# A change to a kernel

A Trainium2 kernel in raw Bass. Each change is traced through the code before it is run; then its result is given, and at the end why.

## The inputs

From the reference program:

~~~python
D_MODEL = 1024
BATCH = 1
SEQ = 512
DEPTH = 2
CHUNK = 64
Q_BLOCK = 128
EPS = 1e-6
D_PLE = 256
D_FF = 2816
A_HEADS = 8
A_KV_HEADS = 2
A_HEAD_DIM = 64
A_WINDOW = 128
A_WINDOW_CHUNKS = A_WINDOW // CHUNK
S5_CH = 256
S5_GROUP = 16
S5_GROUPS = S5_CH // S5_GROUP
S5_STATE = 64
C_HEADS = 8
C_HEAD_DIM = 64
C_Q_RANK = 256
C_KV_RANK = 128
IDX_HEADS = 4
IDX_DIM = 64
TOPK_MAX = 256
D_HEADS = 4
D_HEAD_DIM = 64
EV_WIDTHS = (A_HEADS * A_HEAD_DIM, A_KV_HEADS * A_HEAD_DIM, A_KV_HEADS * A_HEAD_DIM, S5_CH)
EV_IN = A_HEADS * A_HEAD_DIM + 2 * A_KV_HEADS * A_HEAD_DIM + S5_CH
EV_OUT = A_HEADS * A_HEAD_DIM + S5_CH
OD_WIDTHS = (C_Q_RANK, C_KV_RANK, IDX_DIM, IDX_HEADS,
             2 * D_HEADS * D_HEAD_DIM, 2 * D_HEADS * D_HEAD_DIM, 2 * D_HEADS * D_HEAD_DIM)
OD_IN = C_Q_RANK + C_KV_RANK + IDX_DIM + IDX_HEADS + 6 * D_HEADS * D_HEAD_DIM
OD_OUT = C_HEADS * C_HEAD_DIM + 2 * D_HEADS * D_HEAD_DIM
kernel_name = 'hybrid_streaming_encoder'
~~~

The reference program's inputs, by name, type and shape:

~~~text
x: float32 [1, 512, 1024]
p: float32 [2, 1, 512, 256]
norms: float32 [2, 4, 1024]
ffn_w_gate: float32 [2, 2, 1024, 2816]
ffn_w_up: float32 [2, 2, 1024, 2816]
ffn_w_down: float32 [2, 2, 2816, 1024]
ple_w_gate: float32 [2, 1024, 1024]
ple_w_proj: float32 [2, 256, 1024]
ev_w_in: float32 [1, 1024, 1024]
ev_w_out: float32 [1, 768, 1024]
a_sinks: float32 [1, 8]
s5_lam_re: float32 [1, 16, 64]
s5_lam_im: float32 [1, 16, 64]
s5_log_dt: float32 [1, 16]
s5_b_re: float32 [1, 16, 64, 16]
s5_b_im: float32 [1, 16, 64, 16]
s5_c_re: float32 [1, 16, 16, 64]
s5_c_im: float32 [1, 16, 16, 64]
s5_d: float32 [1, 16, 16]
s5_w_glu: float32 [1, 256, 256]
od_w_in: float32 [1, 1024, 1988]
od_w_out: float32 [1, 1024, 1024]
c_q_norm: float32 [1, 256]
c_kv_norm: float32 [1, 128]
c_w_uq: float32 [1, 256, 512]
c_w_uk: float32 [1, 128, 8, 64]
c_w_uv: float32 [1, 128, 8, 64]
c_w_qidx: float32 [1, 256, 256]
d_lam_q1: float32 [1, 64]
d_lam_k1: float32 [1, 64]
d_lam_q2: float32 [1, 64]
d_lam_k2: float32 [1, 64]
d_head_norm: float32 [1, 128]
final_norm: float32 [1024]
~~~

## The kernel

This version passes the check below. Parts that the changes do not touch are left out, as marked.

~~~python
from contextlib import ExitStack
import math
import concourse.bass as bass
from concourse import mybir
F32 = mybir.dt.float32
F32R = mybir.dt.float32r
I32 = mybir.dt.int32
ACT = mybir.ActivationFunctionType
ALU = mybir.AluOpType
AX_X = mybir.AxisListType.X
MULT, ADD, SUB = ALU.mult, ALU.add, ALU.subtract
P = 128
D = 1024
T = 512
FF = 2816
KD = D // P
NF = FF // P
BLOCKS = 8
SLOTS = 4
AHEAD = 2
EPS = 1e-6
GROUP = 4
QB = 128
NQ = T // QB
CH = 64
HD = 64
SCALE = HD ** -0.5
HEADS = 8
MASKED = -1e30
LOWEST = -3e38
# ... lines 31 to 33 left out
NORMS = 9
S5_G, S5_P, S5_N = 16, 16, 64
S5_J = S5_G // 2
S5_L = 8
# ... lines 38 to 43 stand in the diff
           FFN_UP + FFN_DOWN, OD_IN, OD_OUT, FFN_UP + FFN_DOWN, len(PLE_ORDER))
STARTS = tuple(sum(LENGTHS[:i]) for i in range(len(LENGTHS) + 1))
CHUNKS = STARTS[-1]
# ... lines 47 to 49 left out
IDX = 4
# ... lines 51 to 64 left out
SELECTS = {4: 1, 6: 1, 7: 5, 8: 5, 9: 4, 10: 4, 11: 4, 12: 3, 13: 4, 14: 1}
GROUP_SELECTS = {12: 2, 13: 2, 14: 2, 15: 2, 16: 2, 17: 2, 18: 1, 19: 1, 20: 1, 21: 1, 22: 1, 23: 1, 24: 1,
                 25: 1, 26: 1, 27: 1}
STEPS = ROUNDS + 2
# ... lines 69 to 89 left out
def encoder(nc, A, out):
    with ExitStack() as ctx:
        def sb(name, shape, dt=F32):
            where = nc.sbuf_base
            return ctx.enter_context(nc.sbuf_tensor(name, shape, dt)), where
        def sem(name):
            return ctx.enter_context(nc.semaphore(name))
        h, _ = sb("h", [P, KD, T])
        x_hi, at_x = sb("x_hi", [P, KD, T], F32R)
        x_lo, at_x_lo = sb("x_lo", [P, KD, T], F32R)
        act_hi, at_hi = sb("act_hi", [P, NF * T], F32R)
        act_lo, at_lo = sb("act_lo", [P, NF * T], F32R)
        raw, _ = sb("raw", [P, SLOTS, BLOCKS, P])
        w_hi, _ = sb("w_hi", [P, SLOTS, BLOCKS, P], F32R)
        w_lo, _ = sb("w_lo", [P, SLOTS, BLOCKS, P], F32R)
# ... lines 105 to 113 stand in the diff
        gains, _ = sb("gains", [P, NORMS, KD])
        eps, _ = sb("eps", [P, 1])
        s5_par, _ = sb("s5_par", [P, 3, S5_J])
        sc, _ = sb("sc", [P, 40, S5_J])
        stat, _ = sb("stat", [P, 8, 16])
        job, at_job = sb("job", [P, 4, 64])
        params, _ = sb("params", [P, 16])
        tile_bytes = T * 4
        def over(name, shape, where, dt=F32):
            return nc.alloc_sbuf_tensor_at(name, shape, dt, offset=where)
# ... lines 124 to 195 left out
        lam_prod = over("lam_prod", [P, 2, HD], at_lo + 4 * tile_bytes)
        o_d = over("o_d", [P, 4, T], at_hi + 4 * tile_bytes)
        unused = over("unused", [P, 4, T], at_lo + 4 * tile_bytes)
        q_t = over("q_t", [P, 4, T], at_x)
        k_t = over("k_t", [P, 4, T], at_x + 8192)
# ... lines 201 to 206 stand in the diff
        result = over("result", [P, KD, T], free_lo)
        first_sq = over("first_sq", [P, KD, T], free_lo)
        ps = ctx.enter_context(nc.psum_tensor("ps", [P, 8, T], F32))
        scratch_u = nc.dram_tensor("scratch_u", [S5_G * S5_P, S5_L, S5_C], F32).ap()
        scratch_y = nc.dram_tensor("scratch_y", [S5_G * S5_P, S5_L, S5_C], F32).ap()
        raw_loaded = [sem(f"raw_loaded{i}") for i in range(SLOTS)]
        hi_ready = sem("hi_ready")
        split_ready = sem("split_ready")
        chunk_used = sem("chunk_used")
# ... lines 216 to 223 left out
        sum_step = sem("sum_step")
# ... lines 225 to 227 left out
        rstd_ready = sem("rstd_ready")
# ... lines 229 to 236 left out
        x_free = sem("x_free")
        stored = sem("stored")
# ... lines 239 to 247 stand in the diff
        tab_taps = sem("tab_taps")
        tab_zero = sem("tab_zero")
# ... lines 250 to 271 left out
        def slot_of(first, j):
            return (first + j) % SLOTS
        def turn_of(first, j, i=0):
            return i + (first + j) // SLOTS
        def split_hi(act, first, j, i=0):
            if isinstance(i, int) and first + 4 * i + j >= CHUNKS:
                return
            slot = slot_of(first, j)
            act.wait_ge(raw_loaded[slot], turn_of(first, j, i) * 16 + 16)
            if not isinstance(i, int) or first + 4 * i + j >= SLOTS:
                act.wait_ge(chunk_used, i * 4 + (first + j - SLOTS + 1))
            act.activation(w_hi[:, slot], raw[:, slot], ACT.Copy).then_inc(hi_ready, 1)
        def split_lo(dve, first, j, i=0):
            if isinstance(i, int) and first + 4 * i + j >= CHUNKS:
                return
            slot = slot_of(first, j)
# ... lines 288 to 293 stand in the diff
            return KD * (n - 1) + k + 1
        AFTER = 8
# ... lines 296 to 298 left out
        def gained_lo(dve, n, k):
# ... lines 300 to 302 left out
            dve.scalar_tensor_tensor(out=x_lo[:, k], in0=h[:, k], scalar=gains[:, n, k:k + 1],
                                     in1=x_hi[:, k].bitcast(F32), op0=MULT, op1=SUB)\
               .then_inc(x_lo_ready, 1)
        def reciprocal_root(dve, n):
            dve.wait_ge(std_ready, n + 1)
# ... lines 308 to 314 stand in the diff
            def up(i, b):
# ... lines 316 to 326 stand in the diff
            def two_tiles(i, peeled=False):
                split_lo(dve, first, AHEAD, i)
                split_lo(dve, first, AHEAD + 1, i)
                if peeled and n == 0:
                    split_lo(dve, first, AHEAD + 2, i)
                if peeled:
                    reciprocal_root(dve, n)
                gate(i, 0)
                if not peeled or n:
                    split_lo(dve, first, AHEAD + 2, i)
                up(i, 0)
                split_lo(dve, first, AHEAD + 3, i)
                gate(i, 1)
# ... lines 340 to 349 stand in the diff
                    dve.wait_ge(tile_done, 3 * (2 * q + group) + d + 1)
                else:
                    dve.wait_ge(chunk_used, first + steps * (group + 1))
                dve.scalar_tensor_tensor(out=h[:, k], in0=ps[:, (4, 0)[group] + d], scalar=scale,
                                         in1=h[:, k], op0=MULT, op1=ADD).then_inc(h_ready, 1)
# ... lines 355 to 369 stand in the diff
                split_lo(dve, first, AHEAD + steps + j)
                if j < GROUP:
                    update(j)
                    if j:
                        low(j - 1)
                elif j - GROUP < len(beside):
                    beside[j - GROUP](dve)
                if after and j == AFTER:
                    after(dve)
            for k in range(min(steps, GROUP), KD):
                update(k)
                low(k - 1)
            low(KD - 1)
        def embedding_lo(dve, layer):
            dve.wait_ge(p_hi_ready, layer + 1)
            dve.tensor_tensor(p_lo[:], p_raw[:], p_hi[:].bitcast(F32), SUB).then_inc(p_ready, 1)
        def ple_dve(dve, layer, n, first, last=False):
            def finish_halves(k):
                for half in range(2):
                    cols = slice(half * T // 2, (half + 1) * T // 2)
                    dve.wait_ge(ple_gate, KD * layer + k + 1 + half)
                    dve.tensor_tensor(t2[:, k % 2, cols], ps[:, 4 + k % GROUP, cols],
                                      t1[:, k % 2, cols], MULT).then_inc(ple_term, 1)
                    dve.wait_ge(ple_term, KD * layer + k + 1 + half)
# ... lines 394 to 401 left out
            for j, what in enumerate(PLE_ORDER):
                if what != "G1":
                    split_lo(dve, first, AHEAD + j)
                if what[0] == "G":
# ... lines 406 to 415 left out
                    if last and k == KD - 1:
                        for half in range(2):
                            cols = slice(half * T // 2, (half + 1) * T // 2)
# ... lines 419 to 527 left out
        LAM = 30
# ... lines 529 to 672 left out
        S5_EARLY = {0: s5_angles_dve, 2: s5_zero_order_dve, 3: s5_inputs_dve, 4: s5_powers_dve,
                    5: lambda dve: (s5_rotor_start_dve(dve), s5_rotor_dve(dve, 1)),
                    6: lambda dve: s5_rotor_dve(dve, 2), 7: lambda dve: s5_rotor_dve(dve, 4),
                    8: lambda dve: s5_rotor_dve(dve, 8), 9: lambda dve: s5_rotor_dve(dve, 16),
                    10: lambda dve: s5_rotor_dve(dve, 32)}
        S5_BESIDE = (lambda dve: s5_table_dve(dve, 0), lambda dve: s5_table_dve(dve, 1), lambda dve: s5_outputs_dve(dve, 0),
                     lambda dve: s5_outputs_dve(dve, 1))
# ... lines 680 to 701 left out
                dve.tensor_tensor(glu[:, t], glu[:, t], y_act[:, t], MULT).then_inc(s5["prod_done"], 1)
# ... lines 703 to 711 left out
        def od_dve(dve):
# ... lines 713 to 879 left out
            for j in range(OD_IN):
# ... lines 881 to 897 left out
                left = SELECTS.get(j, 0)
# ... lines 899 to 926 left out
            dve.wait_ge(split_ready, first + OD_IN + 4)
# ... lines 928 to 944 left out
        def _(dve):
            dve.wait_ge(gains_loaded, 16)
            for k in range(KD):
                gained_lo(dve, 0, k)
                if k == 0:
                    split_lo(dve, 0, 0)
# ... lines 951 to 968 stand in the diff
            dve.wait_ge(end["rstd"], 1)
            blocks = [P, NQ, QB]
            dve.tensor_tensor(t1[:, 0].rearrange("p (m q) -> p m q", m=NQ),
                              ident[:].unsqueeze(1).to_broadcast(blocks),
# ... lines 973 to 979 left out
        def _(sp):
            sp.dma_start(gains[:], A["gains"]).then_inc(gains_loaded, 16)
            for slot in range(SLOTS):
                sp.dma_start(raw[:, slot], A["weights"][slot]).then_inc(raw_loaded[slot], 16)
# ... lines 984 to 988 left out
            def load(place):
                sp.wait_ge(split_ready, place - SLOTS + 1)
# ... lines 991 to 1029 left out
            after = -(-STARTS[8] // SLOTS)
# ... lines 1031 to 1035 left out
            rows = out.rearrange("(k p) t -> p k t", p=P)
# ... lines 1037 to 1040 left out
            sp.dma_start(rows[:, 0:POOL_OUT], result[:, 0:POOL_OUT]).then_inc(stored, 16)
            sp.wait_ge(stored, 16 * KD // 2)
        def sum_squares(pool, n, between=None):
            done = sums_before(n)
            if n == 0:
                for k in range(1, KD):
                    pool.wait_ge(first_squared, k + 1)
                    if k > 1:
                        pool.wait_ge(sum_step, k - 1)
                    pool.tensor_tensor(sumsq[:], first_sq[:, 0] if k == 1 else sumsq[:],
                                       first_sq[:, k], ADD).then_inc(sum_step, 1)
                return
            for k in range(KD - 1 if n == NORMS - 1 else KD):
# ... lines 1054 to 1056 left out
                if k == 0:
                    pool.wait_ge(ssq_ready, n)
                    pool.tensor_tensor(sumsq[:], h[:, 0], h[:, 0], MULT).then_inc(sum_step, 1)
                    done += 1
                    continue
                pool.tensor_tensor(square[:, k % 2], h[:, k], h[:, k], MULT).then_inc(sum_step, 1)
                pool.wait_ge(sum_step, done + 1)
# ... lines 1064 to 1069 stand in the diff
                              (c0_im, "s5_c_im")):
                pool.dma_start(dst[:], A[name]).then_inc(tab_in, 16)
        def placed_zero(pool):
            pool.wait_ge(chunk_used, STARTS[0] + FFN_UP + NF // 2 + 6)
            pool.memset(placed[:], 0.0).then_inc(tab_zero, 1)
        def ev_pool(pool):
# ... lines 1076 to 1079 left out
            for m in range(NQ):
                if m == 2:
                    pool.wait_ge(chunk_used, STARTS[2])
                    pool.dma_start(w_glu[:], A["w_glu"]).then_inc(glu_loaded, 16)
                pool.wait_ge(ev["recip"], m + 1)
                pool.tensor_tensor(prob[m % 2][:], prob[m % 2][:],
                                   stat[:, 4 + m % 2, 0:HEADS].unsqueeze(2)
                                   .to_broadcast([P, HEADS, P]), MULT).then_inc(ev["normed"], 1)
        def load_embedding(pool, layer, segment):
            pool.wait_ge(chunk_used, STARTS[segment + 1] - NF // 2 + 3)
            pool.dma_start(p_raw[:], A["pT"][layer].rearrange("(k p) t -> p k t", p=P))\
                .then_inc(p_loaded, 16)
        def od_pool(pool):
# ... lines 1093 to 1115 left out
            def d_scale(i):
                pool.wait_ge(od_s["d_rstd"], 1)
                blocks = o_d[:, i].rearrange("p (m d) -> p m d", m=NQ)
                pool.tensor_tensor(blocks, blocks, stat[:, 5, NQ * i:NQ * i + NQ].unsqueeze(2)
                                   .to_broadcast([P, NQ, P]), MULT).then_inc(od_s["d_scaled"], 1)
# ... lines 1121 to 1129 left out
        def _(pool):
# ... lines 1131 to 1133 left out
            pool.memset(ident[:], 0.0).then_inc(const_ready, 1)
            pool.wait_ge(const_ready, 4)
            pool.affine_select(out=ident[:], in_=ident[:], compare_op=ALU.not_equal, fill=1.0,
# ... lines 1137 to 1153 stand in the diff
            for k in range(POOL_OUT):
                pool.tensor_scalar(result[:, k], h[:, k], gains[:, 8, k:k + 1], None, MULT)\
                    .then_inc(end["gained"], 1)
            pool.wait_ge(end["copied"], 1)
            pool.wait_ge(end["gained"], POOL_OUT)
# ... lines 1159 to 1161 left out
        def root(act, n):
            act.wait_ge(ssq_ready, n + 1)
            act.activation(std[:], ps[:, 3 if n in (3, 7) else 4], ACT.Sqrt, bias=eps[:, 0:1],
                           scale=1.0 / D).then_inc(std_ready, 1)
        def gained_hi(act, n, k):
            if n == 0:
                act.wait_ge(h_loaded[k // 2], 16)
            else:
                act.wait_ge(h_ready, tiles_before(n, k))
# ... lines 1171 to 1182 stand in the diff
                if split or not peeled:
                    split_hi(act, first, AHEAD, i)
                    split_hi(act, first, AHEAD + 1, i)
# ... lines 1186 to 1191 stand in the diff
                    split_hi(act, first, AHEAD + 2, i)
                product_hi(i * 2, 0)
# ... lines 1194 to 1212 stand in the diff
                split_hi(act, first, AHEAD + steps + j)
                if j < GROUP and n < NORMS - 1:
                    gained_hi(act, n, j)
                if after and j == at:
                    after(act)
            if then:
                then(act)
            if n < NORMS - 1:
                for k in range(min(steps, GROUP), KD):
                    gained_hi(act, n, k)
        def embedding_hi(act, layer):
            act.wait_ge(p_loaded, 16 * (layer + 1))
            act.activation(p_hi[:], p_raw[:], ACT.Copy).then_inc(p_hi_ready, 1)
        def ple_act(act, layer, n, first, last=False):
            for j, what in enumerate(PLE_ORDER):
                if what != "G1":
                    split_hi(act, first, AHEAD + j)
                if what[0] == "G":
# ... lines 1231 to 1238 left out
                    if last and k == KD - 1:
                        for half in range(2):
                            cols = slice(half * T // 2, (half + 1) * T // 2)
# ... lines 1242 to 1250 left out
        def s5_turned_act(act):
            for half in range(4):
                act.wait_ge(tab_pe, half + 1)
                dst = (w_re, w_im)[half // 2]
                act.activation(dst[:, 4 * (half % 2):4 * (half % 2) + 4],
                               ps[:, 4 + half].rearrange("p (j q) -> p j q", j=4), ACT.Copy)\
                   .then_inc(tab_act, 1)
        def s5_taps_act(act):
            act.wait_ge(tab_pe, 5)
            act.activation(taps[:], ps[0:S5_P, 4:8].rearrange("p b (g x) -> p (b g) x", g=4),
                           ACT.Copy).then_inc(tab_taps, 1)
# ... lines 1262 to 1317 left out
            def gate(t):
                act.wait_ge(s5["glu_done"], t + 1)
                if t == 0:
                    act.wait_ge(y_moved, 32)
                act.activation(glu[:, t], ps[:, t], ACT.Sigmoid).then_inc(s5["gate_ready"], 1)
# ... lines 1323 to 1459 left out
        def _(act):
# ... lines 1461 to 1471 left out
            for k in range(KD):
                act.activation(first_sq[:, k], h[:, k], ACT.Square).then_inc(first_squared, 1)
                if k in (0, 3, 7):
                    split_hi(act, STARTS[0], 1 + k // 3)
            act.wait_ge(const_ready, 5)
            ffn_up_act(act, 0, 0, STARTS[0], split=False)
            def angles(act):
# ... lines 1479 to 1496 stand in the diff
                cols = slice(half * T // 2, (half + 1) * T // 2)
                act.wait_ge(h_ready, tiles_before(8, KD - 1) + half)
                act.activation(std[:, cols], h[:, KD - 1, cols], ACT.Square)\
                   .then_inc(end["square"], 1)
            act.wait_ge(end["sums"], 1)
            act.activation(stat[:, 4, 0:NQ], ps[:, 0, 0:NQ], ACT.Sqrt, bias=eps[:, 0:1],
                           scale=1.0 / D).then_inc(end["std"], 1)
            act.wait_ge(end["spread"], 2)
            act.activation(rstd[:], ps[:, 2], ACT.Copy).then_inc(end["copied"], 1)
        def in_chunk(pe, first, j, bank, i=0, n=None, rhs=(x_hi, x_lo), between=None, freed=None,
                     rows=range(KD)):
            slot = slot_of(first, j)
            if n == 0:
                pe.wait_ge(hi_ready, 1)
            else:
                pe.wait_ge(split_ready, i * 4 + (first + j + 1))
            if n:
                pe.wait_ge(h_ready, tiles_before(n, GROUP))
            for k in rows:
                if between:
                    between(k)
                if n is not None:
                    pe.wait_ge(x_lo_ready, KD * n + k + 1)
                for part, (w, x) in enumerate(((w_hi, rhs[0]), (w_hi, rhs[1]), (w_lo, rhs[0]))):
                    if n == 0 and k == 0 and part == 2:
                        pe.wait_ge(split_ready, 1)
                    last = pe.matmul(ps[:, bank], w[:, slot, k], x[:, k],
                                     start=(k == 0 and part == 0), stop=(k == KD - 1 and part == 2))
                if freed and k < KD - 1:
                    last.then_inc(freed, 1)
            if rows[-1] == KD - 1:
                last.then_inc(chunk_used, 1)
        def down_chunk(pe, first, j, group, start, stop_, rhs_hi, rhs_lo, i=0, whole=True,
                       inside={}):
            slot = slot_of(first, j)
            pe.wait_ge(split_ready, i * 4 + (first + j + 1))
# ... lines 1533 to 1543 left out
            last.then_inc(chunk_used, 1)
        def squares(pe, n):
            pe.wait_ge(sum_step, sums_before(n + 1))
# ... lines 1547 to 1567 stand in the diff
                def rhs(a, m):
                    return lambda row: a[:, bass.ds((m * 2 + row) * T, T)]
                def static(a, m):
# ... lines 1571 to 1582 left out
                if steps > 8:
                    with pe.Fori(0, 2, 1) as i:
                        for j in range(4):
                            at = i * 4 + (1 + j)
# ... lines 1587 to 1594 left out
                    chunk(m)
                    m += 1
        def ffn_pe(pe, f, n, first, between={}):
# ... lines 1598 to 1604 stand in the diff
                k = int(what[1])
                if what[0] == "P":
                    if k == 0:
# ... lines 1608 to 1611 left out
                    slot = slot_of(first, j)
                    pe.wait_ge(split_ready, first + j + 1)
# ... lines 1614 to 1620 left out
                    last.then_inc(chunk_used, 1)
# ... lines 1622 to 1626 left out
                in_chunk(pe, first, j, k % GROUP, n=n if k == 0 else None,
                         freed=x_free if k == KD - 1 and n + 1 < NORMS - 1 else None)
# ... lines 1629 to 1649 left out
        def s5_taps_pe(pe):
            pe.wait_ge(tab, TAB["outputs"])
            pe.wait_ge(tab_act, 5)
            for j in range(S5_J):
                for whole in (False, True):
                    for part, (b, c0, c) in enumerate(((bb_re, c0_re, c_re), (bb_im, c0_im, c_im))):
                        for half in range(2):
                            rows = slice(S5_N * half, S5_N * half + S5_N)
# ... lines 1658 to 1938 left out
                out_tile(place, 4, d, od_part_bank(t), od_s["part"])
# ... lines 1940 to 2036 left out
        gate, up = (_out_tiles(np, g[n][i, j]) for n in ("ffn_w_gate", "ffn_w_up"))
# ... lines 2038 to 2040 left out
        gate = _out_tiles(np, g["ple_w_gate"][i])
# ... lines 2042 to 2065 left out
    gains = np.concatenate([g["norms"].reshape(8, D), g["final_norm"][None]], 0)
# ... lines 2067 to 2094 left out
~~~

## The check

Each version is built for the chip and then run in the instruction-level simulator with its race detector on. The run must end, and the outputs must be finite and agree with the reference within bounds. A version can fail by a data race, a semaphore race, a deadlock, NaN or inf, wrong values, a read of memory that it has not written, or a refusal by the build. The simulator fills memory that was never written with NaN and refuses most reads of bytes that still belong to an earlier tile.

## Change 1, to the kernel above

~~~diff
--- before.py
+++ after.py
@@ -38,6 +38,10 @@
 S5_C = T // S5_L
 S5_T = 2
 FFN_UP, FFN_DOWN = 2 * NF, NF
+PLAIN = 4
+FAST = NF - PLAIN
+HALF = T // 2
+KH = KD // 2
 EV_IN, EV_OUT, OD_IN, OD_OUT = 8, 6, 16, 8
 PLE_ORDER = ("P0", "G0", "G1", "G2", "G3", "G4", "P1", "G5", "G6", "G7")
 LENGTHS = (FFN_UP + FFN_DOWN, EV_IN, EV_OUT, FFN_UP + FFN_DOWN, len(PLE_ORDER),
@@ -105,9 +109,9 @@
         t1, at_t1 = sb("t1", [P, 2, T])
         t2, at_t2 = sb("t2", [P, 2, T])
         square, at_square = sb("square", [P, 2, T])
-        rstd, _ = sb("rstd", [P, T])
         std, at_std = sb("std", [P, T])
         sumsq, at_sumsq = sb("sumsq", [P, T])
+        rstd, _ = sb("rstd", [P, T])
         ident, _ = sb("ident", [P, P])
         ones, _ = sb("ones", [P, P])
         minus, _ = sb("minus", [P, 1])
@@ -201,6 +205,15 @@
         v_h = over("v_h", [P, 4, T], at_x_lo)
         sm = [over(f"sm{i}", [P, T], a) for i, a in enumerate(
             (at_t1, at_t1 + 2048, at_t2, at_t2 + 2048, at_square, at_square + 2048))]
+        raw_half, wf_hi, wf_lo = (a[:].rearrange("p s (h b) f -> p (s h) (b f)", h=2)
+                                  for a in (raw, w_hi, w_lo))
+        w_sum = over("w_sum", [P, 4, T], at_square)
+        act_f = over("act_f", [P, NF * T], at_lo)
+        xn = over("xn", [P, KD, T], at_lo + 6 * tile_bytes)
+        x_sum = over("x_sum", [P, 4, KH, HALF], at_lo + 14 * tile_bytes)
+        xs_hi = over("xs_hi", [P, 4, KH, HALF], at_hi + 6 * tile_bytes, F32R)
+        xs_lo = over("xs_lo", [P, 4, KH, HALF], at_hi + 14 * tile_bytes, F32R)
+        part_sum = over("part_sum", [P, 4, T], at_x)
         p_raw = over("p_raw", [P, PLE_K, T], at_hi)
         p_hi = over("p_hi", [P, PLE_K, T], at_hi + 2 * tile_bytes, F32R)
         p_lo = over("p_lo", [P, PLE_K, T], at_hi + 4 * tile_bytes, F32R)
@@ -239,9 +252,11 @@
         out_ready = sem("out_ready")
         end = {n: sem(f"end_{n}") for n in ("square", "sums", "std", "rstd", "diag", "spread",
                                             "copied", "gained", "out")}
-        ffn_sems = [{n: sem(f"ffn{i}_{n}") for n in (
+        ffn_sems = {n: sem(f"ffn_{n}") for n in (
             "gate_scaled", "silu_done", "up_scaled", "prod_done", "act_hi_ready", "act_ready")}
-            for i in range(4)]
+        fast = {n: sem(f"fast_{n}") for n in (
+            "x_gained", "x_normed", "x_sums", "x_passed", "x_hi", "x_ready", "w_sums", "t_hi",
+            "t_ready", "product", "copied")}
         tab = sem("tab")
         tab_act = sem("tab_act")
         tab_pe = sem("tab_pe")
@@ -288,6 +303,21 @@
             dve.wait_ge(hi_ready, i * 4 + (first + j + 1))
             dve.tensor_tensor(w_lo[:, slot], raw[:, slot], w_hi[:, slot].bitcast(F32), SUB)\
                .then_inc(split_ready, 1)
+        def counted(each, f, i, b, n):
+            return i * (2 * each) + (each * (b - PLAIN + FAST * f) + n)
+        def halves_of(first, b):
+            turn = 2 * (first % SLOTS)
+            t2 = (turn + 4) % (2 * SLOTS)
+            t4 = t2 + 1 + b % 2
+            return {"own": slice(turn, turn + 2), "B11": turn, "B21": turn + 1,
+                    "T13": slice((turn + 2), (turn + 4)), "T1": turn + 2, "T3": turn + 3,
+                    "T24": slice(t2, t4 + 1, t4 - t2), "T2": t2, "T4": t4,
+                    "B22": (turn + 7) % (2 * SLOTS)}
+        def banks_of(b):
+            return ((5, 6, 7), (0, 1, 2))[b % 2]
+        def quarter(a, o):
+            rows = slice(0, KH) if o == 4 else slice(KH, KD)
+            return a[:, rows, slice(HALF, T) if o == 6 else slice(0, HALF)]
         def z_base(n):
             return 0 if n == 1 else EV_IN
         def tiles_before(n, k):
@@ -308,7 +338,7 @@
             dve.reciprocal(rstd[:], std[:]).then_inc(rstd_ready, 1)
             dve.wait_ge(rstd_ready, n + 1)
         def ffn_up_dve(dve, f, n, first):
-            s = ffn_sems[f]
+            s = ffn_sems
             def gate(i, b):
                 dve.wait_ge(chunk_used, i * 4 + (first + 2 * b + 1))
                 dve.tensor_tensor(t1[:, b], ps[:, 2 * b], rstd[:], MULT).then_inc(s["gate_scaled"], 1)
@@ -316,11 +346,11 @@
                 dve.wait_ge(chunk_used, i * 4 + (first + 2 * b + 2))
                 dve.tensor_tensor(t2[:, b], ps[:, 2 * b + 1], rstd[:], MULT)\
                    .then_inc(s["up_scaled"], 1)
-                dve.wait_ge(s["up_scaled"], i * 2 + (b + 1))
-                dve.wait_ge(s["silu_done"], i * 2 + (b + 1))
+                dve.wait_ge(s["up_scaled"], i * 2 + (b + 1) + NF * f)
+                dve.wait_ge(s["silu_done"], i * 2 + (b + 1) + NF * f)
                 dve.tensor_tensor(t2[:, b], t2[:, b], t1[:, b], MULT).then_inc(s["prod_done"], 1)
             def low(i, b):
-                dve.wait_ge(s["act_hi_ready"], i * 2 + (b + 1))
+                dve.wait_ge(s["act_hi_ready"], i * 2 + (b + 1) + NF * f)
                 span = bass.ds((i * 2 + b) * T, T)
                 dve.tensor_tensor(act_lo[:, span], t2[:, b], act_hi[:, span].bitcast(F32), SUB)\
                    .then_inc(s["act_ready"], 1)
@@ -340,10 +370,125 @@
                 low(i, 0)
                 up(i, 1)
                 low(i, 1)
+            def weight_sums(i, b):
+                slot = slot_of(first, 2 * b)
+                own = raw_half[:, 2 * slot:2 * slot + 4]
+                for k in range(2):
+                    dve.wait_ge(raw_loaded[slot + k], turn_of(first, 2 * b + k, i) * 16 + 16)
+                dve.tensor_tensor(w_sum[:, 0:2], own[:, 0:4:3],
+                                  own[:, 2].unsqueeze(1).to_broadcast([P, 2, T]), ADD)\
+                   .then_inc(fast["w_sums"], 1)
+                dve.wait_ge(fast["w_sums"], counted(3, f, i, b, 1))
+                dve.tensor_tensor(w_sum[:, 2], w_sum[:, 0], own[:, 3], ADD)\
+                   .then_inc(fast["w_sums"], 1)
+                dve.wait_ge(fast["w_sums"], counted(3, f, i, b, 2))
+                dve.tensor_tensor(w_sum[:, 3], w_sum[:, 2], own[:, 1], ADD)\
+                   .then_inc(fast["w_sums"], 1)
+            def sums_lo(i, b, which):
+                at = halves_of(first, b)[("T24", "T13")[which]]
+                src = w_sum[:, 2:4] if which == 0 else w_sum[:, 0:2]
+                opening = isinstance(i, int) and 2 * i + b == PLAIN
+                dve.wait_ge(fast["t_hi"], counted(2, f, i, b, 2 - which if opening else 1 + which))
+                dve.tensor_tensor(wf_lo[:, at], src, wf_hi[:, at].bitcast(F32), SUB)\
+                   .then_inc(fast["t_ready"], 1)
+            def own_lo(i, b, which):
+                slot = slot_of(first, 2 * b)
+                at = halves_of(first, b)[("own", "B22")[which]]
+                src = raw_half[:, 2 * slot:2 * slot + 2] if which == 0 else raw_half[:, 2 * slot + 3]
+                dve.wait_ge(hi_ready, i * 4 + (first + 2 * b + which + 1))
+                dve.tensor_tensor(wf_lo[:, at], src, wf_hi[:, at].bitcast(F32), SUB)\
+                   .then_inc(split_ready, 1)
+            def gate_left(i, b):
+                dve.wait_ge(fast["product"], counted(5, f, i, b, 4))
+                dve.wait_ge(fast["copied"], counted(4, f, i, b, 1))
+                dve.tensor_tensor(t1[:, b % 2, 0:HALF], ps[:, banks_of(b)[1], 0:HALF],
+                                  part_sum[:, 0, HALF:], ADD).then_inc(s["gate_scaled"], 1)
+            def up_right(i, b):
+                dve.wait_ge(fast["copied"], counted(4, f, i, b, 4))
+                dve.tensor_tensor(t2[:, b % 2, HALF:], part_sum[:, 3, HALF:], part_sum[:, 1, HALF:],
+                                  ADD)
+            def up_left(i, b):
+                dve.wait_ge(chunk_used, i * 4 + (first + 2 * b + 1))
+                dve.tensor_tensor(t2[:, b % 2, 0:HALF], ps[:, banks_of(b)[2], 0:HALF],
+                                  part_sum[:, 2, HALF:], ADD).then_inc(s["up_scaled"], 1)
+            def product(i, b):
+                dve.wait_ge(s["up_scaled"], i * 2 + (b + 1) + NF * f)
+                dve.wait_ge(s["silu_done"], i * 2 + (b + 1) + NF * f)
+                dve.scalar_tensor_tensor(out=act_f[:, bass.ds((i * 2 + b) * T, T)],
+                                         in0=t2[:, b % 2], scalar=-1.0, in1=t1[:, b % 2],
+                                         op0=MULT, op1=MULT).then_inc(s["prod_done"], 1)
+            def residual_sums():
+                done = 4 * f
+                right, left = slice(HALF, T), slice(0, HALF)
+                upper, lower = slice(0, KH), slice(KH, KD)
+                dve.wait_ge(fast["x_normed"], 2 * f + 2)
+                dve.tensor_tensor(x_sum[:, 0], xn[:, lower, right], xn[:, upper, right], SUB)\
+                   .then_inc(fast["x_sums"], 1)
+                dve.tensor_tensor(x_sum[:, 2], xn[:, upper, left], xn[:, upper, right], SUB)\
+                   .then_inc(fast["x_sums"], 1)
+                dve.wait_ge(fast["x_sums"], done + 1)
+                dve.scalar_tensor_tensor(out=x_sum[:, 1], in0=x_sum[:, 0], scalar=-1.0,
+                                         in1=xn[:, upper, left], op0=MULT, op1=SUB)\
+                   .then_inc(fast["x_sums"], 1)
+                dve.wait_ge(fast["x_sums"], done + 3)
+                dve.scalar_tensor_tensor(out=x_sum[:, 3], in0=x_sum[:, 1], scalar=-1.0,
+                                         in1=xn[:, lower, left], op0=MULT, op1=SUB)\
+                   .then_inc(fast["x_sums"], 1)
+            def residual_lo(o):
+                dve.wait_ge(fast["x_hi"], 7 * f + o + 1)
+                if o < 4:
+                    dst, src, hi = xs_lo[:, o], x_sum[:, o], xs_hi[:, o]
+                else:
+                    dst, src, hi = (quarter(a, o) for a in (x_lo, xn, x_hi))
+                dve.tensor_tensor(dst, src, hi.bitcast(F32), SUB).then_inc(fast["x_ready"], 1)
+            def fast_tile(i, b, more=True, down=False):
+                if more:
+                    weight_sums(i, b + 1)
+                    sums_lo(i, b + 1, 0)
+                gate_left(i, b)
+                if more:
+                    own_lo(i, b + 1, 0)
+                if down:
+                    split_lo(dve, first, FFN_UP)
+                up_right(i, b)
+                if more:
+                    sums_lo(i, b + 1, 1)
+                    own_lo(i, b + 1, 1)
+                if down:
+                    split_lo(dve, first, FFN_UP + 1)
+                up_left(i, b)
+                product(i, b)
             two_tiles(0, peeled=True)
-            with dve.Fori(1, NF // 2, 1) as i:
-                two_tiles(i)
-        def down_dve(dve, n, first, steps, q, scale, after=None, early={}, beside=(), split=0):
+            split_lo(dve, first, 6)
+            split_lo(dve, first, 7)
+            weight_sums(2, 0)
+            residual_sums()
+            for o in range(4):
+                residual_lo(o)
+            own_lo(2, 0, 0)
+            gate(1, 0)
+            up(1, 0)
+            sums_lo(2, 0, 1)
+            gate(1, 1)
+            low(1, 0)
+            sums_lo(2, 0, 0)
+            for o in range(4, 7):
+                residual_lo(o)
+            up(1, 1)
+            own_lo(2, 0, 1)
+            low(1, 1)
+            with dve.Fori(PLAIN // 2, NF // 2 - 1, 1) as i:
+                fast_tile(i, 0)
+                fast_tile(i, 1)
+            fast_tile(NF // 2 - 1, 0)
+            fast_tile(NF // 2 - 1, 1, more=False, down=True)
+        def down_dve(dve, n, first, steps, q, scale, after=None, early={}, beside=(), split=0, f=None):
+            def act_low(t):
+                s = ffn_sems
+                dve.wait_ge(s["act_hi_ready"], t + 1 + NF * f)
+                span = slice(t * T, (t + 1) * T)
+                dve.tensor_tensor(act_lo[:, span], act_f[:, span], act_hi[:, span].bitcast(F32), SUB)\
+                   .then_inc(s["act_ready"], 1)
             def update(k):
                 group, d = divmod(k, GROUP)
                 if d < GROUP - 1:
@@ -355,15 +500,11 @@
             def low(k):
                 if n < NORMS - 1:
                     gained_lo(dve, n, k)
-            loops = 0 if early else steps // 4
-            if loops > 1:
-                with dve.Fori(0, loops, 1) as i:
-                    for j in range(4):
-                        split_lo(dve, first, AHEAD + j, i)
-            else:
-                loops = 0
-            for j in range(4 * loops + split, steps):
+            for j in range(split, steps):
                 split_lo(dve, first, AHEAD + j)
+                if f is not None:
+                    for t in range(PLAIN + 2 * j, min(PLAIN + 2 * j + 2, NF)):
+                        act_low(t)
                 if j in early:
                     early[j](dve)
             for j in range(steps):
@@ -951,18 +1092,18 @@
             split_lo(dve, 0, 1)
             ffn_up_dve(dve, 0, 0, STARTS[0])
             down_dve(dve, 1, STARTS[0] + FFN_UP, NF // 2, 0, 0.5,
-                     early=S5_EARLY, beside=S5_BESIDE)
+                     early=S5_EARLY, beside=S5_BESIDE, f=0)
             ev_in_dve(dve, 1, STARTS[1])
             ev_dve(dve)
             down_dve(dve, 2, STARTS[2], EV_OUT // 2, 1, 1.0, split=2)
             ffn_up_dve(dve, 1, 2, STARTS[3])
-            down_dve(dve, 3, STARTS[3] + FFN_UP, NF // 2, 2, 0.5, lambda v: embedding_lo(v, 0))
+            down_dve(dve, 3, STARTS[3] + FFN_UP, NF // 2, 2, 0.5, lambda v: embedding_lo(v, 0), f=1)
             ple_dve(dve, 0, 3, STARTS[4])
             ffn_up_dve(dve, 2, 4, STARTS[5])
-            down_dve(dve, 5, STARTS[5] + FFN_UP, NF // 2, 3, 0.5)
+            down_dve(dve, 5, STARTS[5] + FFN_UP, NF // 2, 3, 0.5, f=2)
             od_dve(dve)
             ffn_up_dve(dve, 3, 6, STARTS[8])
-            down_dve(dve, 7, STARTS[8] + FFN_UP, NF // 2, 5, 0.5, lambda v: embedding_lo(v, 1))
+            down_dve(dve, 7, STARTS[8] + FFN_UP, NF // 2, 5, 0.5, lambda v: embedding_lo(v, 1), f=3)
             ple_dve(dve, 1, 7, STARTS[9], last=True)
             dve.wait_ge(end["std"], 1)
             dve.reciprocal(stat[:, 5, 0:NQ], stat[:, 4, 0:NQ]).then_inc(end["rstd"], 1)
@@ -1064,6 +1205,14 @@
                 pool.tensor_tensor(sumsq[:], sumsq[:], square[:, k % 2], ADD).then_inc(sum_step, 1)
                 done += 2
                 pool.wait_ge(sum_step, done)
+        def normalised(pool, f, n):
+            pool.wait_ge(rstd_ready, n + 1)
+            for half in range(2):
+                rows = slice(KH * half, KH * half + KH)
+                pool.wait_ge(fast["x_gained"], KD * f + KH * half + KH)
+                pool.tensor_tensor(xn[:, rows], xn[:, rows],
+                                   rstd[:].unsqueeze(1).to_broadcast([P, KH, T]), MULT)\
+                    .then_inc(fast["x_normed"], 1)
         def s5_loads(pool):
             pool.wait_ge(chunk_used, STARTS[0] + FFN_UP)
             for dst, name in ((b_re, "s5_b_re"), (b_im, "s5_b_im"), (c0_re, "s5_c_re"),
@@ -1137,17 +1286,21 @@
                                base=0, pattern=[[-1, P]], channel_multiplier=1)\
                 .then_inc(const_ready, 1)
             sum_squares(pool, 0)
+            normalised(pool, 0, 0)
             s5_loads(pool)
             sum_squares(pool, 1, placed_zero)
             pool.wait_ge(chunk_used, STARTS[1])
             ev_pool(pool)
             sum_squares(pool, 2)
+            normalised(pool, 1, 2)
             load_embedding(pool, 0, 3)
             sum_squares(pool, 3)
             sum_squares(pool, 4)
+            normalised(pool, 2, 4)
             sum_squares(pool, 5)
             od_pool(pool)
             sum_squares(pool, 6)
+            normalised(pool, 3, 6)
             load_embedding(pool, 1, 8)
             sum_squares(pool, 7)
             sum_squares(pool, 8)
@@ -1171,12 +1324,12 @@
             act.activation(x_hi[:, k], h[:, k], ACT.Copy, scale=gains[:, n, k:k + 1])\
                .then_inc(x_hi_ready, 1)
         def ffn_up_act(act, f, n, first, split=True):
-            s = ffn_sems[f]
+            s = ffn_sems
             def silu(tile, b):
-                act.wait_ge(s["gate_scaled"], tile + 1)
+                act.wait_ge(s["gate_scaled"], tile + 1 + NF * f)
                 act.activation(t1[:, b], t1[:, b], ACT.Silu).then_inc(s["silu_done"], 1)
             def product_hi(tile, b):
-                act.wait_ge(s["prod_done"], tile + 1)
+                act.wait_ge(s["prod_done"], tile + 1 + NF * f)
                 act.activation(act_hi[:, bass.ds(tile * T, T)], t2[:, b], ACT.Copy)\
                    .then_inc(s["act_hi_ready"], 1)
             def two_tiles(i, peeled=False):
@@ -1186,6 +1339,7 @@
                 if not split and peeled:
                     split_hi(act, first, AHEAD + 2, i)
                 if peeled:
+                    gained()
                     root(act, n)
                 silu(i * 2, 0)
                 if split or not peeled:
@@ -1194,19 +1348,110 @@
                 split_hi(act, first, AHEAD + 3, i)
                 silu(i * 2 + 1, 1)
                 product_hi(i * 2 + 1, 1)
+            def gained():
+                if n == 0:
+                    act.wait_ge(sum_step, KD - 1)
+                for k in range(KD):
+                    act.activation(xn[:, k], h[:, k], ACT.Copy, scale=gains[:, n, k:k + 1])\
+                       .then_inc(fast["x_gained"], 1)
+            def own_hi(i, b, which):
+                slot = slot_of(first, 2 * b)
+                at = halves_of(first, b)[("own", "B22")[which]]
+                src = raw_half[:, 2 * slot:2 * slot + 2] if which == 0 else raw_half[:, 2 * slot + 3]
+                act.wait_ge(raw_loaded[slot + which], turn_of(first, 2 * b + which, i) * 16 + 16)
+                if isinstance(i, int) and 2 * i + b == PLAIN:
+                    act.wait_ge(chunk_used, first + (5, 8)[which])
+                elif which == 0:
+                    act.wait_ge(fast["product"], counted(5, f, i, b - 1, 4))
+                else:
+                    act.wait_ge(chunk_used, i * 4 + (first + 2 * b - 1))
+                act.activation(wf_hi[:, at], src, ACT.Copy).then_inc(hi_ready, 1)
+            def sums_hi(i, b, which):
+                at = halves_of(first, b)[("T24", "T13")[which]]
+                src = w_sum[:, 2:4] if which == 0 else w_sum[:, 0:2]
+                if isinstance(i, int) and 2 * i + b == PLAIN:
+                    act.wait_ge(chunk_used, first + (7, 6)[which])
+                else:
+                    act.wait_ge(fast["product"], counted(5, f, i, b - 1, (3, 5)[which]))
+                act.wait_ge(fast["w_sums"], counted(3, f, i, b, (3, 1)[which]))
+                act.activation(wf_hi[:, at], src, ACT.Copy).then_inc(fast["t_hi"], 1)
+            def copy_part(i, b, which):
+                bank = banks_of(b)[(0, 2, 0, 0)[which]]
+                act.wait_ge(fast["product"], counted(5, f, i, b, (1, 2, 3, 5)[which]))
+                act.wait_ge(s["up_scaled" if which else "gate_scaled"], i * 2 + b + NF * f)
+                act.activation(part_sum[:, which, HALF:], ps[:, bank, 0:HALF],
+                               ACT.Copy).then_inc(fast["copied"], 1)
+            def silu_left(i, b):
+                act.wait_ge(s["gate_scaled"], i * 2 + (b + 1) + NF * f)
+                act.activation(t1[:, b % 2, 0:HALF], t1[:, b % 2, 0:HALF], ACT.Silu)
+            def silu_right(i, b):
+                act.wait_ge(chunk_used, i * 4 + (first + 2 * b + 2))
+                act.wait_ge(s["prod_done"], i * 2 + (b - 1) + NF * f)
+                act.activation(t1[:, b % 2, HALF:], ps[:, banks_of(b)[0], 0:HALF], ACT.Silu)\
+                   .then_inc(s["silu_done"], 1)
+            def residual_hi(o):
+                if o < 4:
+                    act.wait_ge(fast["x_sums"], 4 * f + (1, 3, 3, 4)[o])
+                    dst, src = xs_hi[:, o], x_sum[:, o]
+                else:
+                    if o == 4:
+                        act.wait_ge(fast["x_passed"], (KD - 1) * f + KH)
+                    else:
+                        act.wait_ge(chunk_used, first + 2 * PLAIN)
+                    dst, src = (quarter(a, o) for a in (x_hi, xn))
+                act.activation(dst, src, ACT.Copy).then_inc(fast["x_hi"], 1)
+            def fast_tile(i, b, more=True, down=False):
+                copy_part(i, b, 0)
+                copy_part(i, b, 1)
+                copy_part(i, b, 2)
+                if more:
+                    sums_hi(i, b + 1, 0)
+                    own_hi(i, b + 1, 0)
+                if down:
+                    act.wait_ge(fast["product"], counted(5, f, i, b, 4))
+                    split_hi(act, first, FFN_UP)
+                copy_part(i, b, 3)
+                if more:
+                    sums_hi(i, b + 1, 1)
+                if down:
+                    split_hi(act, first, FFN_UP + 1)
+                silu_left(i, b)
+                if more:
+                    own_hi(i, b + 1, 1)
+                silu_right(i, b)
             two_tiles(0, peeled=True)
-            with act.Fori(1, NF // 2, 1) as i:
-                two_tiles(i)
-        def down_act(act, n, first, steps, after=None, at=AFTER, split=0, early={}, then=None):
-            loops = 0 if early else steps // 4
-            if loops > 1:
-                with act.Fori(0, loops, 1) as i:
-                    for j in range(4):
-                        split_hi(act, first, AHEAD + j, i)
-            else:
-                loops = 0
-            for j in range(4 * loops + split, steps):
+            split_hi(act, first, 6)
+            split_hi(act, first, 7)
+            for o in range(4):
+                residual_hi(o)
+            own_hi(2, 0, 0)
+            silu(2, 0)
+            sums_hi(2, 0, 1)
+            product_hi(2, 0)
+            silu(3, 1)
+            sums_hi(2, 0, 0)
+            for o in range(4, 7):
+                residual_hi(o)
+            own_hi(2, 0, 1)
+            product_hi(3, 1)
+            with act.Fori(PLAIN // 2, NF // 2 - 1, 1) as i:
+                fast_tile(i, 0)
+                fast_tile(i, 1)
+            fast_tile(NF // 2 - 1, 0)
+            fast_tile(NF // 2 - 1, 1, more=False, down=True)
+        def down_act(act, n, first, steps, after=None, at=AFTER, split=0, early={}, then=None, f=None):
+            def act_high(t):
+                s = ffn_sems
+                span = slice(t * T, (t + 1) * T)
+                act.wait_ge(s["prod_done"], t + 1 + NF * f)
+                if t >= 6:
+                    act.wait_ge(chunk_used, first - 1)
+                act.activation(act_hi[:, span], act_f[:, span], ACT.Copy).then_inc(s["act_hi_ready"], 1)
+            for j in range(split, steps):
                 split_hi(act, first, AHEAD + j)
+                if f is not None:
+                    for t in range(PLAIN + 2 * j, min(PLAIN + 2 * j + 2, NF)):
+                        act_high(t)
                 if j in early:
                     early[j](act)
             for j in range(steps):
@@ -1479,18 +1724,18 @@
                 act.wait_ge(tab, TAB["angles"])
                 act.activation(sc[:, SIN:SIN + 4], sc[:, SIN:SIN + 4], ACT.Sin).then_inc(tab_act, 1)
             down_act(act, 1, STARTS[0] + FFN_UP, NF // 2, early={1: angles},
-                     then=lambda a: (s5_turned_act(a), s5_taps_act(a)))
+                     then=lambda a: (s5_turned_act(a), s5_taps_act(a)), f=0)
             ev_in_act(act, 1, STARTS[1])
             ev_act(act)
             down_act(act, 2, STARTS[2], EV_OUT // 2, split=2)
             ffn_up_act(act, 1, 2, STARTS[3])
-            down_act(act, 3, STARTS[3] + FFN_UP, NF // 2, lambda a: embedding_hi(a, 0))
+            down_act(act, 3, STARTS[3] + FFN_UP, NF // 2, lambda a: embedding_hi(a, 0), f=1)
             ple_act(act, 0, 3, STARTS[4])
             ffn_up_act(act, 2, 4, STARTS[5])
-            down_act(act, 5, STARTS[5] + FFN_UP, NF // 2)
+            down_act(act, 5, STARTS[5] + FFN_UP, NF // 2, f=2)
             od_act(act)
             ffn_up_act(act, 3, 6, STARTS[8])
-            down_act(act, 7, STARTS[8] + FFN_UP, NF // 2, lambda a: embedding_hi(a, 1))
+            down_act(act, 7, STARTS[8] + FFN_UP, NF // 2, lambda a: embedding_hi(a, 1), f=3)
             ple_act(act, 1, 7, STARTS[9], last=True)
             act.activation(stat[:, 6, 0:1], eps[:, 0:1], ACT.Sqrt)
             for half in range(2):
@@ -1547,21 +1792,57 @@
             pe.matmul(ps[:, 3 if n in (3, 7) else 4], ones[:], sumsq[:], start=True, stop=True)\
               .then_inc(ssq_ready, 1)
         def ffn_up_pe(pe, f, n, first):
-            s = ffn_sems[f]
+            s = ffn_sems
             if n == 4:
                 for rows in (range(KD - 1), range(KD - 1, KD)):
                     for j in range(2):
                         in_chunk(pe, first, j, j, n=n, rows=rows)
                 squares(pe, n)
-            for j in range(2 if n == 4 else 0, 4):
-                in_chunk(pe, first, j, j, n=n if j == 0 else None)
+            for j in range(2 if n == 4 else 0, 2 * PLAIN):
+                if j >= 4:
+                    pe.wait_ge(s[("gate_scaled", "up_scaled")[j % 2]], j // 2 - 1 + NF * f)
+                in_chunk(pe, first, j, j % 4, n=n if j == 0 else None,
+                         freed=fast["x_passed"] if j == 2 * PLAIN - 1 else None)
                 if j == (1 if n else 2):
                     squares(pe, n)
-            with pe.Fori(1, NF // 2, 1) as i:
-                for j in range(4):
-                    tile = i * 2 + j // 2
-                    pe.wait_ge(s["up_scaled"] if j % 2 else s["gate_scaled"], tile - 1)
-                    in_chunk(pe, first, j, j, i)
+            def product(bank, at, hi, lo, start, stop, done):
+                for k in range(KH):
+                    cols = slice(k * P, (k + 1) * P)
+                    for part, (w, x) in enumerate(((wf_hi, hi), (wf_hi, lo), (wf_lo, hi))):
+                        last = pe.matmul(ps[:, bank, 0:HALF], w[:, at, cols], x[:, k],
+                                         start=(start and k == 0 and part == 0),
+                                         stop=(stop and k == KH - 1 and part == 2),
+                                         skip_group_check=True)
+                last.then_inc(done, 1)
+            def fast_tile(i, b):
+                first_bank, left_bank, right_bank = banks_of(b)
+                at = halves_of(first, b)
+                def mixed(o):
+                    return xs_hi[:, o], xs_lo[:, o]
+                def plain(o):
+                    return quarter(x_hi, o), quarter(x_lo, o)
+                pe.wait_ge(split_ready, i * 4 + (first + 2 * b + 1))
+                pe.wait_ge(fast["x_ready"], 7 * f + 5)
+                pe.wait_ge(s["silu_done"], i * 2 + (b - 1) + NF * f)
+                product(first_bank, at["B11"], *plain(4), True, False, fast["product"])
+                pe.wait_ge(fast["t_ready"], counted(2, f, i, b, 2))
+                pe.wait_ge(s["up_scaled"], i * 2 + (b - 1) + NF * f)
+                product(right_bank, at["T1"], *mixed(0), True, False, fast["product"])
+                pe.wait_ge(fast["copied"], counted(4, f, i, b, 1))
+                product(first_bank, at["T2"], *mixed(1), False, False, fast["product"])
+                pe.wait_ge(fast["x_ready"], 7 * f + 6)
+                pe.wait_ge(s["gate_scaled"], i * 2 + (b - 1) + NF * f)
+                product(left_bank, at["B21"], *plain(5), True, True, fast["product"])
+                pe.wait_ge(fast["copied"], counted(4, f, i, b, 3))
+                product(first_bank, at["T3"], *mixed(2), False, False, fast["product"])
+                pe.wait_ge(split_ready, i * 4 + (first + 2 * b + 2))
+                product(right_bank, at["B22"], *mixed(3), False, True, chunk_used)
+                pe.wait_ge(fast["x_ready"], 7 * f + 7)
+                pe.wait_ge(fast["copied"], counted(4, f, i, b, 4))
+                product(first_bank, at["T4"], *plain(6), False, True, chunk_used)
+            with pe.Fori(PLAIN // 2, NF // 2, 1) as i:
+                fast_tile(i, 0)
+                fast_tile(i, 1)
         def down_pe(pe, first, steps, ready, between={}, tiles=None, inside={}):
             for group in range(2):
                 begin = first + steps * group
@@ -1598,7 +1879,7 @@
             ffn_up_pe(pe, f, n, first)
             pe.wait_ge(std_ready, n + 1)
             def ready(pe, m):
-                pe.wait_ge(ffn_sems[f]["act_ready"], m * 2 + 2)
+                pe.wait_ge(ffn_sems["act_ready"], m * 2 + 2 + NF * f)
             down_pe(pe, first + FFN_UP, NF // 2, ready, between)
         def ple_pe(pe, layer, n, first):
             for j, what in enumerate(PLE_ORDER):
~~~

### Trace

1. The hunks in order.
- Constants PLAIN=4, FAST=18, HALF=256, KH=4.
- `rstd` moves behind `sumsq`, so `square`, `std` and `sumsq` are adjacent.
- Overlays: `w_sum` on those three; `act_f`, `xn`, `x_sum` in `act_lo`; `xs_hi`, `xs_lo` in `act_hi`; `part_sum` in `x_hi`; half-slot views of `raw`, `w_hi`, `w_lo`.
- One `ffn_sems` set, cumulative over four FFNs, plus eleven `fast` semaphores.
- Helpers for counts, halves, banks and quarters.
- DVE, ACT and PE: four plain tiles, then 18 tiles of seven half-size products each on banks 5,6,7 or 0,1,2.
- `down_*`: the Fori goes, and `act_high`/`act_low` come in. Pool gains `normalised`.

2. Space. `w_sum` needs 8192 bytes: `square` 4096, `std` 2048, `sumsq` 2048. `xn` spans tiles 6..13 and `x_sum` 14..21 of the 22 in `act_lo`; `xs_hi` and `xs_lo` span the same in `act_hi`. All fit, and nothing grows. Semaphores fall from 24 to 17 here.

3. Does the algebra give gate and up? With G, U split into upper/lower rows u, l and X into columns L, R: `w_sum` = Gu+Uu, Ul+Uu, Gu+Uu+Ul, and that plus Gl. `x_sum` = XlR−XuR, XuR−XlR−XuL, XuL−XuR, XlR+XuL−XuR−XlL. The first bank holds GuXuL, then adds T2, T3, T4. Gate left is GlXlL+GuXuL. In T4's sum XuL cancels, XuR keeps Gu and XlR keeps Gl, which is gate right. Up right, `part_sum[3]+part_sum[1]`, gives −UuXuR−UlXlR; up left, the right bank plus `part_sum[2]`, gives −UuXuL−UlXlL. `scalar=-1.0` in `product` restores the sign. `xn` already carries gain and `rstd`, so no later scaling is missing.

4. Counts. `counted(5,f,2,0,n)` = 20+5(−4+18f)+n = 90f+n, right for tile 4. Per FFN: `gate_scaled`, `up_scaled`, `silu_done`, `prod_done` each rise 4+18=22. `act_hi_ready` and `act_ready` also rise 4+18, with j=0..8 covering t=4..21. `x_passed` rises 7, matching `(KD - 1) * f + KH`; `x_hi` rises 7.

5. Opening tile order: ACT issues `sums_hi(2,0,1)` before `sums_hi(2,0,0)`. Could `sums_lo` take the wrong increment? For the opening it waits `2 - which`: 1 for T13, 2 for T24. This agrees; other tiles use `1 + which` in the opposite order.

6. Weight halves. The firsts are 0, 80, 156, 246, so turn is 0 or 4. At turn 0: own 0,1; T1,T3 at 2,3; T2 at 4; T4 at 5 or 6; B22 at 7. Opening overwrites: own waits `first + 5` (chunk 4 done), T13 6, T24 7, B22 8, each the chunk in that slot. Later: own waits product 4 of the previous tile (B21), T24 product 3 (T2), T13 product 5 (T3), B22 the previous tile's B22 through `first + 2 * b - 1`. T4 alternates, so the previous T4 is not overwritten; the one two tiles back precedes on TensorE, whose matmuls complete in program order, as the Trainium skill's tensor engine page states.

7. Last tile, 21. `split_hi(act, first, FFN_UP)` takes halves 0,1, and its own `chunk_used` bound (first+41) would not cover B21 of tile 21. The extra `wait_ge(fast["product"], counted(5, f, i, b, 4))` does. `FFN_UP+1` takes T1,T3 after `copy_part(i, b, 3)`, which waited product 5. Down chunks 2 and 3 need `chunk_used` first+43 and first+44, past T2, B22 and T4.

8. Raw slots: a reload waits `split_ready`. `own_lo` follows `weight_sums` on DVE and waits `hi_ready`, so both the DVE sums and ACT's read are over.

9. PSUM. First bank: `copy_part` 0 waits product 1 and T2 waits `copied` 1; copy 2 waits product 3 and T3 waits `copied` 3; copy 3 waits product 5 and T4 waits `copied` 4. Right bank: copy 1 precedes copy 2 on ACT, so `copied` 3 before T3 also covers B22. Reuse at tile t+2: `silu_done`, `up_scaled`, `gate_scaled` at t+1 cover the readers of tile t. Tile 5 on banks 0..2 waits for 4 on each, so plain tiles 2 and 3 are drained. Each `start` sits in a bank of its own, and the PSUM page says that the hardware allows a synchronised read of a partial sum in mid-group.

10. Down group 0 writes banks 4..7. `ready` for m=0 needs only plain tiles 0,1, so is tile 20 drained from 5..7? Down's first chunk needs `split_lo(dve, first, FFN_UP)`, behind `product(20)` on DVE, which waited `silu_done` 21. That closes it.

11. `part_sum` lies in rows 0..3, right half, of `x_hi`; quarters 4,5,6 are the other three, so no live residual is hit. Copies into it for tile t wait `gate_scaled` or `up_scaled` at t. Residual 4 overwrites rows 0..3 left while chunk 7 runs: `x_passed` 4 means those rows are consumed. Residuals 5,6 wait for chunk 7 to end (`chunk_used` first+8).

12. `xn` is gained on ACT, multiplied on Pool after `rstd_ready` and `x_gained`, read after `x_normed`. For n=0 `first_sq` may overlap it: `wait_ge(sum_step, KD - 1)` means the sums have read it. `act_f` tile 6 lands on `xn`, after `residual_lo(6)` on the same DVE queue, which waited for ACT's last read. `act_high` for t≥6 lands on `xs_*`: `chunk_used` first−1 is B22 of tile 21, the last product to read them; T4 uses `plain(6)`.

13. `w_sum` over `std` and `sumsq`: `weight_sums(2, 0)` follows `reciprocal_root`, whose `std_ready` came after `ssq_ready`, so both are consumed. Rewriting for the next tile follows `sums_lo`, which waited ACT's `t_hi`.

14. Unincremented writes: `up_right` precedes `up_left` on DVE, and `silu_left` precedes `silu_right` on ACT. Both queues are strict FIFO, so the later increment stands for both. `silu_right` overwrites `t1` only after `prod_done` t−1.

15. Cycle? Middle tile t: DVE's weight sums, then ACT copies 0..2 from PE products 1..3, `sums_hi(t+1,0)`, `sums_lo`, product 4, `gate_left`, `own_hi/lo`, copy 3, B22, T4, `silu_right`, `product`. Each wait points to an earlier step. In the opening, DVE reaches `gate(1,0)` after `own_lo(2,0,0)`, whose ACT half needs only chunk 4. Plain chunks 4..7 need gates and ups of tiles 0,1, done in the peeled pair. In down, chunk j−2 needs 2j−2 tiles, and 4+2j are ready.

16. `s5_loads` starts at `chunk_used` 44, when `part_sum` may still be read by `up_left(21)`. The destinations are in omitted lines, so no overlap is shown.

17. Weighing: shapes, counts, bank reuse and aliases all close. The riskiest new access is down's first write to banks 5..7 behind tile 20, closed by the `split_lo` of `FFN_UP` after `product(20)`. The unseen S5 destinations remain the residual doubt. The forecast is a pass.

Verdict before the run: it passes the check (chance of passing: 77 in 100).

### Result

The version passed the check. It also gave the right result on a Trainium2 chip.

## Why change 1 passed

A near version read memory that it had not written, or went out of bounds:

~~~text
RuntimeError: Attempt to read data for sbuf tensor raw_half_141 (id: 122) accessed memory that's potentially conflicting with
  - raw (line 98, 
~~~

From that version to this one:

~~~diff
--- before.py
+++ after.py
@@ -104,7 +104,7 @@
         act_hi, at_hi = sb("act_hi", [P, NF * T], F32R)
         act_lo, at_lo = sb("act_lo", [P, NF * T], F32R)
-        raw, at_raw = sb("raw", [P, SLOTS, BLOCKS, P])
-        w_hi, at_w_hi = sb("w_hi", [P, SLOTS, BLOCKS, P], F32R)
-        w_lo, at_w_lo = sb("w_lo", [P, SLOTS, BLOCKS, P], F32R)
+        raw, _ = sb("raw", [P, SLOTS, BLOCKS, P])
+        w_hi, _ = sb("w_hi", [P, SLOTS, BLOCKS, P], F32R)
+        w_lo, _ = sb("w_lo", [P, SLOTS, BLOCKS, P], F32R)
         t1, at_t1 = sb("t1", [P, 2, T])
         t2, at_t2 = sb("t2", [P, 2, T])
@@ -206,7 +206,6 @@
         sm = [over(f"sm{i}", [P, T], a) for i, a in enumerate(
             (at_t1, at_t1 + 2048, at_t2, at_t2 + 2048, at_square, at_square + 2048))]
-        raw_half = over("raw_half", [P, 2 * SLOTS, T], at_raw)
-        wf_hi = over("wf_hi", [P, 2 * SLOTS, T], at_w_hi, F32R)
-        wf_lo = over("wf_lo", [P, 2 * SLOTS, T], at_w_lo, F32R)
+        raw_half, wf_hi, wf_lo = (a[:].rearrange("p s (h b) f -> p (s h) (b f)", h=2)
+                                  for a in (raw, w_hi, w_lo))
         w_sum = over("w_sum", [P, 4, T], at_square)
         act_f = over("act_f", [P, NF * T], at_lo)
@@ -389,5 +388,6 @@
                 at = halves_of(first, b)[("T24", "T13")[which]]
                 src = w_sum[:, 2:4] if which == 0 else w_sum[:, 0:2]
-                dve.wait_ge(fast["t_hi"], counted(2, f, i, b, which + 1))
+                opening = isinstance(i, int) and 2 * i + b == PLAIN
+                dve.wait_ge(fast["t_hi"], counted(2, f, i, b, 2 - which if opening else 1 + which))
                 dve.tensor_tensor(wf_lo[:, at], src, wf_hi[:, at].bitcast(F32), SUB)\
                    .then_inc(fast["t_ready"], 1)
@@ -1801,5 +1801,5 @@
             for j in range(2 if n == 4 else 0, 2 * PLAIN):
                 if j >= 4:
-                    pe.wait_ge(s["up_scaled"] if j % 2 else s["gate_scaled"], j // 2 - 1)
+                    pe.wait_ge(s[("gate_scaled", "up_scaled")[j % 2]], j // 2 - 1 + NF * f)
                 in_chunk(pe, first, j, j % 4, n=n if j == 0 else None,
                          freed=fast["x_passed"] if j == 2 * PLAIN - 1 else None)
~~~

The place most easily broken is the half-slot addressing. The DMA queue fills `raw` by that name: `sp.dma_start(raw[:, slot], A["weights"][slot])`. The fast tiles then read the same bytes as halves, in `weight_sums`, `own_lo` and `own_hi`. The line that keeps this right is `raw_half, wf_hi, wf_lo = (a[:].rearrange("p s (h b) f -> p (s h) (b f)", h=2)`, with `for a in (raw, w_hi, w_lo)`: each name is an access pattern on the original tensor, so writer and reader share one tensor.

The near version had `raw_half = over("raw_half", [P, 2 * SLOTS, T], at_raw)`, a separate tensor at the address of `raw`, which nothing wrote under that name. Its message names `raw_half_141` as the tensor read and `raw` as the conflicting one. The first such read is likely in `weight_sums` or `own_hi`; the printed text names no instruction. The deciding rule comes from the message and the stated check: the simulator refuses most reads of bytes that still belong to another tensor, as it did this read through an overlay. `wf_hi` and `wf_lo` were overlays as well; no failure on them was run.

Overlays such as `w_sum`, `xn` and `act_f` stay legal because each is written under its own name before it is read.

The trace in hindsight. The forecast was right, but the deciding point was never tested. Step 1 lists "half-slot views of `raw`, `w_hi`, `w_lo`", and step 8 closes only the ordering of slot reloads; no step asks under which name the bytes were written. Steps 3 to 7 and 9 to 13 close the algebra, counts, half and bank reuse and aliasing, and their numbers recount correctly. Step 14 rests completion of the earlier write on queue FIFO alone. Step 16 left the S5 destinations open because they stand in omitted lines; the pass shows no conflict there in the simulator, and the chip run also gave the right result.

To carry over. When a change re-shapes a buffer that other code fills under its old name, check whether the new name is a view of that tensor or a separate overlay at its address, and who writes the bytes under the name that is read.
